# A change to a kernel

A Trainium2 kernel in Tile for eight cores. Each change is traced through the code before it is run; then its result is given, and at the end why.

## The inputs

From the reference program:

~~~python
D_MODEL = 1024
BATCH = 1
SEQ = 1024
DEPTH = 1
N_META = 16
D_MIX = D_MODEL
HEAD_DIM = 64
D_ATTN = D_MIX // 2
N_ATTN_HEADS = D_ATTN // HEAD_DIM
D_CONV = D_MIX - D_ATTN
N_CONV_GROUPS = D_CONV // HEAD_DIM
CONV_WIDTH = 3
D_FF = 4 * D_MODEL
Q_BLOCK = 128
EPS = 1e-5
NEG_INF = -1e30
D_IN_PROJ = 3 * D_ATTN + N_ATTN_HEADS + 3 * D_CONV
kernel_name = "hymba_fox_shortconv_block"
_drawn_inputs = setup_float32
def setup_float32(seed: int = 0) -> dict:
    key = jax.random.key(0)
    ks = jax.random.split(key, 14)
    f32 = jnp.float32
    x = jax.random.normal(ks[0], (BATCH, SEQ, D_MODEL), f32)
    meta_tokens = jax.random.normal(ks[1], (N_META, D_MODEL), f32)
    norm_mix_g = 1.0 + 0.02 * jax.random.normal(ks[2], (DEPTH, D_MODEL), f32)
    w_in = jax.random.normal(ks[3], (DEPTH, D_MODEL, D_IN_PROJ), f32) * D_MODEL ** -0.5
    b_f = (jnp.linspace(1.0, 6.0, N_ATTN_HEADS, dtype=f32)[None, :]
           + 0.1 * jax.random.normal(ks[4], (DEPTH, N_ATTN_HEADS), f32))
    conv_w = jax.random.normal(ks[5], (DEPTH, CONV_WIDTH, D_CONV), f32) * CONV_WIDTH ** -0.5
    out_norm_g = 1.0 + 0.02 * jax.random.normal(ks[6], (DEPTH, D_MIX), f32)
    w_out = jax.random.normal(ks[7], (DEPTH, D_MIX, D_MODEL), f32) * D_MIX ** -0.5
    norm_mlp_g = 1.0 + 0.02 * jax.random.normal(ks[8], (DEPTH, D_MODEL), f32)
    w_ff1 = jax.random.normal(ks[9], (DEPTH, D_MODEL, D_FF), f32) * D_MODEL ** -0.5
    w_ff2 = jax.random.normal(ks[10], (DEPTH, D_FF, D_MODEL), f32) * D_FF ** -0.5
    final_norm_g = 1.0 + 0.02 * jax.random.normal(ks[11], (D_MODEL,), f32)
    return {"x": x, "meta_tokens": meta_tokens, "norm_mix_g": norm_mix_g, "w_in": w_in,
            "b_f": b_f, "conv_w": conv_w, "out_norm_g": out_norm_g, "w_out": w_out,
            "norm_mlp_g": norm_mlp_g, "w_ff1": w_ff1, "w_ff2": w_ff2,
            "final_norm_g": final_norm_g}
def setup_float32(seed=0):
    import zlib
    import numpy as np
    out = dict(_drawn_inputs(seed))
    spreads = {}
    factors = {'out_norm_g': 3.647, 'norm_mlp_g': 3.935, 'final_norm_g': 2.827}
    for name, (base, spread) in spreads.items():
        noise = np.random.default_rng([zlib.crc32(name.encode()), seed]).standard_normal(out[name].shape)
        drawn = base * np.exp(spread * noise) if base else spread * noise
        out[name] = __import__('jax').numpy.asarray(drawn.astype(out[name].dtype))
    for name, factor in factors.items():
        out[name] = (out[name] * factor).astype(out[name].dtype)
    return out
def setup_inputs():
    return {k: jnp.asarray(v).astype(jnp.bfloat16) for k, v in setup_float32(0).items()}
~~~

## The kernel

This version passes the check below.

~~~python
from contextlib import ExitStack
import concourse.bass as bass
from concourse import mybir
from concourse.libnrt import PhysicalAddress, get_dma_mask_from_physical, logical_to_physical_core_id
BF = mybir.dt.bfloat16
F32 = mybir.dt.float32
ALU = mybir.AluOpType
ACTF = mybir.ActivationFunctionType
AX = mybir.AxisListType
NC = 8
RG = [list(range(NC))]
D = 1024
L = 1040
NM = 16
S = 1024
EPS = 1e-5
NEG = -1e30
def input_shard_spec():
    return {}
def kernel(tc, ins, outs):
    nc = tc.nc
    x, meta = ins["x"], ins["meta_tokens"]
    w_in, w_out = ins["w_in"], ins["w_out"]
    w1, w2 = ins["w_ff1"], ins["w_ff2"]
    out = outs[0]
    V, A, T, G, SY = nc.vector, nc.scalar, nc.tensor, nc.gpsimd, nc.sync
    pid = SY.partition_id()
    with (
        tc.manual_schedule(),
        tc.tile_pool(name="const", bufs=1) as cp,
        tc.tile_pool(name="psS", bufs=2, space=bass.MemoryType.PSUM) as pS,
        tc.tile_pool(name="psM", bufs=2, space=bass.MemoryType.PSUM) as pM,
        tc.tile_pool(name="psB", bufs=4, space=bass.MemoryType.PSUM) as pB,
        tc.tile_pool(name="wts", bufs=1) as wp,
        tc.tile_pool(name="mid", bufs=1) as mp,
    ):
        def pss(shape, dt=F32):
            return pS.tile(shape, dt, name="pss", tag="S")
        def psm(shape, dt=F32):
            return pM.tile(shape, dt, name="psm", tag="M")
        def psb(shape, dt=F32):
            return pB.tile(shape, dt, name="psb", tag="B")
        warm = cp.tile([128, 512], BF, name="warm")
        V.memset(warm[:], 1.0)
        epsf = cp.tile([128, 1], F32, name="epsf")
        V.memset(epsf[:], EPS)
        def rsq(o, i, scale, bias):
            A.activation(o, i, ACTF.Ln, scale=scale, bias=bias)
            A.activation(o, o, ACTF.Exp, scale=-0.5)
        A.preload_act_table_set("natural_log_exp_and_others")
        w1s = wp.tile([128, 8, 4096], BF, name="w1s")
        w2s = wp.tile([128, 16, 1024], BF, name="w2s")
        qT = mp.tile([128, S], BF, name="qT")
        kT = mp.tile([128, L], BF, name="kT")
        cS = mp.tile([128, L], BF, name="cS")
        cu = mp.tile([128, L], BF, name="cu")
        bS = mp.tile([128, S], BF, name="bS")
        vS = mp.tile([128, 9, 65], BF, name="vS")
        yT = [mp.tile([128, 512], BF, name=f"yT{h}") for h in range(2)]
        yall = [mp.tile([128, 8, 64], BF, name=f"yall{h}") for h in range(2)]
        xres = [mp.tile([128, 512], BF, name=f"xres{h}") for h in range(2)]
        h1 = [[mp.tile([128, 512], BF if h or not p else F32, name=f"h1{h}{p}") for p in range(2)] for h in range(2)]
        hnT = [mp.tile([128, 8, 64], BF, name=f"hnT{h}") for h in range(2)]
        gfin = mp.tile([128, 512], BF, name="gfin")
        aT = mp.tile([128, 2, 16, 128], BF, name="aT")
        gmix = cp.tile([128, 8], BF, name="gmix")
        gmlp = cp.tile([128, 8], BF, name="gmlp")
        gout = cp.tile([128, 1], BF, name="gout")
        bfb = cp.tile([128, 8], BF, name="bfb")
        cw = cp.tile([128, 3], BF, name="cw")
        wf = cp.tile([128, 8, 8], BF, name="wf")
        with (
            tc.tile_pool(name="early", bufs=1) as ep,
            tc.tile_pool(name="work", bufs=2) as kp,
            ExitStack() as stack,
        ):
            xTc = [ep.tile([128, 8, 256], BF, name=f"xT{c}") for c in range(4)]
            win = ep.tile([128, 8, 3, 128], BF, name="win")
            x0 = ep.tile([128, D], BF, name="x0")
            xm = ep.tile([16, D], BF, name="xm")
            xo = ep.tile([128, 8, 128], BF, name="xo")
            xmT = ep.tile([128, 8, 16], BF, name="xmT")
            vT = ep.tile([64, L], BF, name="vT")
            xn = [ep.tile([128, D], BF, name=f"xn{m}") for m in range(2)]
            wo = ep.tile([128, 8, 1024], BF, name="wo")
            def after(d, prev):
                tc.add_manual_dep(d.ins, prev.ins.name,
                                  mybir.DependencyInfo(mybir.DependencyClass.Sync, mybir.DependencyReason.DATA),
                                  reason="pace")
            wi = w_in[0].rearrange("(k p) e -> p k e", p=128)
            A.dma_start(out=gmix[:], in_=ins["norm_mix_g"][0].rearrange("(k p) -> p k", p=128))
            A.dma_start(out=xm[:], in_=meta[:, :])
            A.dma_start(out=bfb[:], in_=ins["b_f"][0:1, :].partition_broadcast(128).rearrange("p a b -> p (a b)"))
            SY.dma_start(out=x0[:], in_=x[0, bass.ds(pid * 128, 128), :])
            SY.dma_start(out=wf[:], in_=wi[:, :, 1536:1544])
            def load_win(s, b):
                return SY.dma_start(out=win[:, :, s, 64 * b:64 * b + 64], in_=wi[:, :, bass.ds(pid * 64 + 512 * s + 1544 * b, 64)])
            for s, b in ((0, 0), (0, 1), (1, 0), (1, 1), (2, 0)):
                load_win(s, b)
            queue = []
            def weights(out, in_):
                d = SY.dma_start(out=out, in_=in_)
                if len(queue) >= 4:
                    after(d, queue[-4])
                queue.append(d)
                return d
            w1r = w1[0].rearrange("(k p) f -> p k f", p=128)
            w2r = w2[0].rearrange("(k p) f -> p k f", p=128)
            def later_loads(trigger):
                d = load_win(2, 1)
                after(d, trigger)
                d = SY.dma_start(out=cw[64:128, :], in_=ins["conv_w"][0, :, bass.ds(pid * 64, 64)].rearrange("a p -> p a"))
                og = ins["out_norm_g"][0].rearrange("(p a) -> p a", a=1)
                SY.dma_start(out=gout[0:64, :], in_=og[bass.ds(pid * 64, 64), :])
                SY.dma_start(out=gout[64:128, :], in_=og[bass.ds(pid * 64 + 512, 64), :])
                wo_r = w_out[0].rearrange("(h c p) n -> h p c n", h=2, p=64)
                for c in range(0, 8, 2):
                    for b in range(2):
                        weights(wo[64 * b:64 * b + 64, c:c + 2, :], wo_r[b][:, c:c + 2, :])
                SY.dma_start(out=gmlp[:], in_=ins["norm_mlp_g"][0].rearrange("(k p) -> p k", p=128))
                for h in range(2):
                    for b in range(2):
                        SY.dma_start(out=xres[h][64 * b:64 * b + 64, :],
                                     in_=x[0, bass.ds(pid * 64 + 512 * h, 64), 512 * b:512 * b + 512])
                gf = ins["final_norm_g"].rearrange("(a d) -> a d", a=1)
                for b in range(2):
                    SY.dma_start(out=gfin[64 * b:64 * b + 64, :],
                                 in_=gf[:, 512 * b:512 * b + 512].partition_broadcast(64).rearrange("p a d -> p (a d)"))
                for g in range(4):
                    for b in range(2):
                        f0 = 512 * (g + 4 * b)
                        for k in range(0, 8, 2):
                            weights(w1s[:, k:k + 2, f0:f0 + 512], w1r[:, k:k + 2, f0:f0 + 512])
                for j in range(16):
                    weights(w2s[:, j:j + 1, :], w2r[:, j:j + 1, :])
            ident = cp.tile([128, 128], BF, name="ident")
            G.memset(ident[:], 0.0)
            G.affine_select(out=ident[:], in_=ident[:], compare_op=ALU.not_equal, fill=1.0,
                            base=0, pattern=[[-1, 128]], channel_multiplier=1)
            z = cp.tile([128, 2, 8], F32, name="z")
            G.memset(z[:], 1e4)
            G.memset(qT[64:128, :], 0.0)
            G.memset(kT[64:128, :], 0.0)
            G.memset(kT[96:97, :], 1.0)
            G.memset(vS[:, :, 64:65], 1.0)
            tri = cp.tile([128, 128], F32, name="tri")
            G.memset(tri[:], 1.0)
            G.affine_select(out=tri[:], in_=tri[:], compare_op=ALU.is_ge, fill=0.0,
                            base=0, pattern=[[1, 128]], channel_multiplier=-1)
            onesf = cp.tile([128, 128], F32, name="onesf")
            G.memset(onesf[:], 1.0)
            gmixf = cp.tile([128, 8], F32, name="gmixf")
            V.tensor_copy(gmixf[:], gmix[:])
            bff = cp.tile([128, 8], F32, name="bff")
            V.tensor_copy(bff[:], bfb[:])
            pref = cp.tile([128, 9], F32, name="pref")
            V.memset(pref[:, 0:1], 0.0)
            zr = mp.tile([128, 8, 2], F32, name="zr")
            cc = stack.enter_context(tc.collective(
                replica_groups=RG, sems=7,
                shared_outs=[t[:] for t in xTc] + [zr[:], yall[0][:], yall[1][:]]))
            def warm_up(n):
                pw = psb([128, 512])
                for _ in range(n):
                    T.matmul(pw[:], lhsT=warm[:, 0:128], rhs=warm[:], start=True, stop=True)
            ss = [kp.tile([128, 2], F32, name=f"ss{m}") for m in range(2)]
            rs = [kp.tile([128, 1], F32, name=f"rs{m}") for m in range(2)]
            rows = [(x0, 128), (xm, 16)]
            def squares(m):
                src, n = rows[m]
                ja = kp.tile([128, 512], BF, name=f"ja{m}", tag="jk")
                jv = kp.tile([128, 512], BF, name=f"jv{m}", tag="jk")
                A.activation(ja[:n, :], src[:n, 0:512], ACTF.Square, accum_out=ss[m][:n, 0:1])
                V.scalar_tensor_tensor(jv[:n, :], src[:n, 512:1024], 1.0, src[:n, 512:1024],
                                       op0=ALU.mult, op1=ALU.mult, accum_out=ss[m][:n, 1:2])
            def inv_rms(m):
                src, n = rows[m]
                V.tensor_tensor(rs[m][:n, :], ss[m][:n, 0:1], ss[m][:n, 1:2], op=ALU.add)
                rsq(rs[m][:n, :], rs[m][:n, :], 1.0 / D, epsf[:n, :])
            warm_up(13)
            squares(1)
            squares(0)
            inv_rms(0)
            for h in range(2):
                V.tensor_scalar(xn[0][:, 512 * h:512 * h + 512], x0[:, 512 * h:512 * h + 512], rs[0][:, 0:1], None, op0=ALU.mult)
            triggers = []
            for h in range(2):
                tp = psm([128, 4, 128], BF)
                for k in range(4):
                    T.transpose(tp[:, k, :], xn[0][:, 512 * h + 128 * k:512 * h + 128 * k + 128], ident[:])
                V.tensor_tensor(xo[:, 4 * h:4 * h + 2, :], tp[:, 0:2, :],
                                gmixf[:, 4 * h:4 * h + 2].unsqueeze(2).broadcast_to([128, 2, 128]), op=ALU.mult)
                for k in range(2, 4):
                    A.activation(xo[:, 4 * h + k, :], tp[:, k, :], ACTF.Copy, scale=gmixf[:, 4 * h + k:4 * h + k + 1])
            for c in range(4):
                inc = cc.remote_dma_broadcast_einops(
                    xTc[c][:], xo[:, 2 * c:2 * c + 2, :].rearrange("p k t -> p (k t)"),
                    remote_sem=cc.sems[c], repeat="R p f -> S p R f")
                triggers.append(cc.last_trigger)
            warm_up(10)
            inv_rms(1)
            V.tensor_scalar(xn[1][:16, :], xm[:, :], rs[1][:16, 0:1], None, op0=ALU.mult)
            tpm = psm([128, 8, 16], BF)
            for k in range(8):
                T.transpose(tpm[:, k, :], xn[1][:16, 128 * k:128 * k + 128], ident[:16, :16])
            V.tensor_tensor(xmT[:], tpm[:], gmixf[:].unsqueeze(2).broadcast_to([128, 8, 16]), op=ALU.mult)
            later_loads(triggers[1])
            pf = psm([128, 2, 8])
            for k in range(8):
                T.matmul(pf[:, 0, :], lhsT=xo[:, k, :], rhs=wf[:, k, :], start=k == 0, stop=k == 7)
            warm_up(2)
            for k in range(8):
                T.matmul(pf[:16, 1, :], lhsT=xmT[:, k, :], rhs=wf[:, k, :], start=k == 0, stop=k == 7)
            V.tensor_tensor(z[:, 0, :], pf[:, 0, :], bff[:], op=ALU.add)
            V.tensor_tensor(z[:16, 1, :], pf[:16, 1, :], bff[:16, :], op=ALU.add)
            ab = cp.tile([128, 2, 8], F32, name="ab")
            A.activation(ab[:], z[:], ACTF.Abs)
            A.activation(ab[:], ab[:], ACTF.Exp, scale=-1.0)
            A.activation(ab[:], ab[:], ACTF.Ln, bias=1.0)
            V.tensor_scalar(z[:], z[:], -1.0, 0.0, op0=ALU.mult, op1=ALU.max)
            nl = cp.tile([128, 8, 2], F32, name="nl")
            V.tensor_tensor(nl[:].rearrange("p s t -> p t s"), z[:], ab[:], op=ALU.add)
            incz = cc.remote_dma_broadcast_einops(zr[:], nl[:].rearrange("p s t -> p (s t)"),
                                                  remote_sem=cc.sems[4], rearrange="R p (S t) -> S p R t")
            for c in range(4):
                cc.wait_inc(cc.sems[c], inc, acquire=[xTc[c][:]])
            cc.wait_inc(cc.sems[4], incz, acquire=[zr[:]])
            maskq = cp.tile([128, 128], BF, name="maskq")
            G.memset(maskq[:], 0.0)
            G.affine_select(out=maskq[:], in_=maskq[:], compare_op=ALU.is_ge, fill=NEG,
                            base=0, pattern=[[-1, 128]], channel_multiplier=1)
            maskk = cp.tile([128, 128], BF, name="maskk")
            G.memset(maskk[:], 0.0)
            G.affine_select(out=maskk[:], in_=maskk[:], compare_op=ALU.is_ge, fill=NEG,
                            base=0, pattern=[[1, 128]], channel_multiplier=-1)
            G.memset(qT[64:67, :], 1.0)
            onesb = cp.tile([128, 64], BF, name="onesb")
            G.memset(onesb[:], 1.0)
            sqs = cp.tile([128, 1], F32, name="sqs")
            G.memset(sqs[:], 0.125)
            G.memset(sqs[64:65, :], EPS ** 0.5)
            nbias = cp.tile([128, 1], F32, name="nbias")
            G.memset(nbias[:], 0.0)
            G.memset(nbias[64:128, :], EPS)
            pairm = cp.tile([128, 128], F32, name="pairm")
            G.memset(pairm[:], 0.0)
            for b in (-64, 0, 64):
                G.affine_select(out=pairm[:], in_=pairm[:], compare_op=ALU.not_equal, fill=1.0,
                                base=b, pattern=[[-1, 128]], channel_multiplier=1)
            cwf = cp.tile([128, 3], F32, name="cwf")
            G.tensor_copy(cwf[64:128, :], cw[64:128, :])
            goutf = cp.tile([128, 1], F32, name="goutf")
            G.tensor_copy(goutf[:], gout[:])
            gmlpf = cp.tile([128, 8], F32, name="gmlpf")
            G.tensor_copy(gmlpf[:], gmlp[:])
            acc = [[psb([128, 512]) for h in range(2)] for s in range(2)] + [[pss([128, 512]) for h in range(2)]]
            def proj(c, s, h):
                for k in range(2):
                    T.matmul(acc[s][h][:].rearrange("p (r t) -> p r t", r=4), lhsT=win[:, 2 * c + k, s, :],
                             rhs=xTc[c][:, 4 * h:4 * h + 4, 128 * k:128 * k + 128],
                             start=c + k == 0, stop=c == 3 and k == 1)
            def proj_qk(c):
                for s in range(2):
                    for h in range(2):
                        proj(c, s, h)
            proj_qk(0)
            def proj_meta(ss):
                pmt = psm([128, 3, 16])
                for s in ss:
                    for k in range(8):
                        T.matmul(pmt[:, s, :], lhsT=win[:, k, s, :], rhs=xmT[:, k, :], start=k == 0, stop=k == 7)
                return pmt
            pmt = proj_meta([1])
            A.activation(kT[0:64, 0:16], pmt[0:64, 1, :], ACTF.Copy)
            V.tensor_copy(cS[64:128, 0:16], pmt[64:128, 1, :])
            proj_qk(1)
            proj_qk(2)
            nlf = cp.tile([128, 9], F32, name="nlf")
            V.tensor_copy(nlf[:, 0:1], zr[:, 0, 1:2])
            V.tensor_copy(nlf[:, 1:9], zr[:, :, 0])
            V.tensor_tensor_scan(pref[:, 1:9], onesf[:, 0:8], nlf[:, 0:8], 0.0, op0=ALU.mult, op1=ALU.add)
            pc = psm([128, 9])
            T.matmul(pc[:], lhsT=tri[:], rhs=nlf[:], start=True, stop=False)
            T.matmul(pc[:], lhsT=onesf[:], rhs=pref[:], start=False, stop=True)
            cum = cp.tile([128, 9], F32, name="cum")
            V.tensor_copy(cum[:], pc[:])
            csp = cp.tile([128, 9, 3], BF, name="csp")
            V.tensor_copy(csp[:, :, 0], cum[:])
            V.tensor_tensor(cum[:], cum[:], csp[:, :, 0], op=ALU.subtract)
            V.tensor_copy(csp[:, :, 1], cum[:])
            V.tensor_tensor(cum[:], cum[:], csp[:, :, 1], op=ALU.subtract)
            V.tensor_copy(csp[:, :, 2], cum[:])
            pmt = proj_meta([2])
            A.activation(vT[0:64, 0:16], pmt[0:64, 2, :], ACTF.Copy)
            V.tensor_tensor(cu[64:128, 0:16], pmt[64:128, 2, :], cS[64:128, 0:16], op=ALU.mult)
            proj(3, 0, 0)
            proj(3, 0, 1)
            pt = psm([128, 512])
            T.matmul(pt[64:67, 0:16], lhsT=csp[:16, 0, :], rhs=ident[:16, :16], start=True, stop=True)
            V.tensor_copy(kT[64:67, 0:16], pt[64:67, 0:16])
            for h in range(2):
                pt = psm([128, 512])
                for j in range(4):
                    T.matmul(pt[64:67, 128 * j:128 * j + 128], lhsT=csp[:, 1 + 4 * h + j, :], rhs=ident[:],
                             start=True, stop=True)
                if h == 0:
                    V.tensor_copy(kT[64:67, 16:528], pt[64:67, :])
                else:
                    A.activation(kT[64:67, 528:1040], pt[64:67, :], ACTF.Copy)
            nmx = cp.tile([128, 8, 3], F32, name="nmx")
            msp = cp.tile([128, 8], BF, name="msp")
            def neg_max(o, i):
                V.tensor_reduce(o, i, axis=AX.X, op=ALU.max, negate=True)
            def meta_max(h):
                pmm = psm([128, 4, 16])
                for i in range(4):
                    q0 = 512 * h + 128 * i
                    T.matmul(pmm[:, i, :], lhsT=qT[:, q0:q0 + 128], rhs=kT[:, 0:16], start=True, stop=True)
                neg_max(nmx[:, 4 * h:4 * h + 4, 1], pmm[:])
            def row_max(i):
                q = qT[:, 128 * i:128 * i + 128]
                nk = 128 * (i + 1)
                for lo in range(0, nk, 512):
                    ps = psm([128, 512]) if i < 4 else psb([128, 512])
                    n = min(512, nk - lo)
                    diag = lo + n == nk
                    T.matmul(ps[:, :n], lhsT=q, rhs=kT[:, 16 + lo:16 + lo + n], start=True, stop=not diag)
                    if diag:
                        T.matmul(ps[:, n - 128:n], lhsT=ident[:], rhs=maskq[:], start=False, stop=True)
                    neg_max(nmx[:, i, 0:1] if lo == 0 else nmx[:, i, 2:3], ps[:, :n])
            def max_join(h):
                V.tensor_reduce(msp[:, 4 * h:4 * h + 4], nmx[:, 4 * h:4 * h + 4, 0:2 + h], axis=AX.X, op=ALU.min)
            def max_rows(h):
                pt = psm([128, 512])
                for i in range(4):
                    T.matmul(pt[96:97, 128 * i:128 * i + 128], lhsT=msp[:, 4 * h + i:4 * h + i + 1], rhs=ident[:], start=True, stop=True)
                A.activation(qT[96:97, 512 * h:512 * h + 512], pt[96:97, :], ACTF.Copy)
            def v_tokens(h):
                pv = psm([128, 5, 64], BF)
                if h == 0:
                    T.transpose(pv[0:16, 0, :], vT[0:64, 0:16], ident[0:64, 0:64])
                for j in range(4):
                    c0 = 16 + 512 * h + 128 * j
                    T.transpose(pv[:, 1 + j, :], vT[0:64, c0:c0 + 128], ident[0:64, 0:64])
                if h == 0:
                    V.tensor_copy(vS[0:16, 0, 0:64], pv[0:16, 0, :])
                V.tensor_copy(vS[:, 1 + 4 * h:5 + 4 * h, 0:64], pv[:, 1:5, :])
            cs = slice(64, 128)
            t1 = [kp.tile([128, 512], BF, name=f"t1c{h}", bufs=1) for h in range(2)]
            t1g = [kp.tile([128, 512], F32, name=f"t1g{h}", bufs=1) for h in range(2)]
            t2c = [kp.tile([128, 512], BF, name=f"t2c{h}", bufs=1) for h in range(2)]
            def conv_vec(h, part):
                lo, t = 512 * h, t1[h][cs, :]
                if part == 0:
                    V.tensor_scalar(t, cu[cs, lo + 14:lo + 526], cwf[cs, 0:1], None, op0=ALU.mult)
                    V.scalar_tensor_tensor(t, cu[cs, lo + 15:lo + 527], cwf[cs, 1:2], t, op0=ALU.mult, op1=ALU.add)
                else:
                    V.scalar_tensor_tensor(t, cu[cs, lo + 16:lo + 528], cwf[cs, 2:3], t, op0=ALU.mult, op1=ALU.add)
                    V.tensor_tensor(t, t, bS[cs, lo:lo + 512], op=ALU.mult)
            def conv_sq(h):
                A.activation(t2c[h][cs, :], t1[h][cs, :], ACTF.Square, scale=0.125)
                G.tensor_scalar(t1g[h][cs, :], t1[h][cs, :], goutf[cs, 0:1], None, op0=ALU.mult)
            class Attend:
                def __init__(self, h):
                    self.h, self.q, self.n, self.p = h, 512 * h, 4 * h + 5, {}
                def geo(self, j):
                    if j == 0:
                        return 16, self.q, 0
                    return 128, max(self.q, 128 * (j - 1)), 16 + 128 * (j - 1)
                def s(self, j):
                    nk, q0, k0 = self.geo(j)
                    n = self.q + 512 - q0
                    diag = j > 4 * self.h
                    ps = psb([128, 512])
                    T.matmul(ps[:nk, :n], lhsT=kT[:, k0:k0 + nk], rhs=qT[:, q0:q0 + n], start=True, stop=not diag)
                    if diag:
                        T.matmul(ps[:, 0:128], lhsT=ident[:], rhs=maskk[:], start=False, stop=True)
                    p = kp.tile([128, 512], BF, name="p", bufs=3)
                    A.activation(p[:nk, :n], ps[:nk, :n], ACTF.Exp)
                    self.p[j] = p
                def pv(self, j):
                    if j == 0:
                        self.o = pss([65, 512])
                    nk, q0, _ = self.geo(j)
                    T.matmul(self.o[:, q0 - self.q:], lhsT=vS[:nk, j, :], rhs=self.p[j][:nk, :self.q + 512 - q0],
                             start=j == 0, stop=j == self.n - 1)
                def sq(self):
                    self.t2 = kp.tile([128, 512], BF, name="t2", tag="jk")
                    A.activation(self.t2[0:65, :], self.o[:], ACTF.Square, scale=sqs[0:65, 0:1])
                def norm_mm(self):
                    h = self.h
                    self.pn = pn = psm([128, 512])
                    T.matmul(pn[cs, :], lhsT=onesb[cs, :], rhs=t2c[h][cs, :], start=True, stop=True)
                    T.matmul(pn[0:64, :], lhsT=onesb[0:65, :], rhs=self.t2[0:65, :], start=True, stop=True)
                def norm(self):
                    h = self.h
                    rr = kp.tile([128, 512], F32, name="rr")
                    rsq(rr[:], self.pn[:], 1.0, nbias[:])
                    G.tensor_tensor(yT[h][cs, :], t1g[h][cs, :], rr[cs, :], op=ALU.mult)
                    V.scalar_tensor_tensor(yT[h][0:64, :], self.o[0:64, :], goutf[0:64, 0:1], rr[0:64, :], op0=ALU.mult, op1=ALU.mult)
            def share(h):
                inc = cc.remote_dma_broadcast_einops(yall[h][:], yT[h][:], remote_sem=cc.sems[5 + h],
                                                     rearrange="R p (S t) -> S p R t")
                cc.wait_inc(cc.sems[5 + h], inc, acquire=[yall[h][:]])
            def pair_sum(s):
                pp = psm([128, 1])
                T.matmul(pp[:], lhsT=pairm[:], rhs=s[:], start=True, stop=True)
                return pp
            acc2 = {}
            rms = {}
            class OutProj:
                def __init__(self, h):
                    self.h = h
                def mm(self):
                    h = self.h
                    po = acc2[h] = psb([128, 512])
                    if h:
                        for b in range(2):
                            T.matmul(po[64 * b:64 * b + 64, :], lhsT=ident[:, 64 * b:64 * b + 64], rhs=xres[h][:], start=True, stop=False)
                    for c in range(8):
                        for b in range(2):
                            T.matmul(po[64 * b:64 * b + 64, :], lhsT=yall[h][:, c, :],
                                     rhs=wo[:, c, 512 * b:512 * b + 512], start=c == 0 and h == 0, stop=c == 7)
                    self.hb = h1[h][0]
                    if h:
                        V.tensor_copy(self.hb[:], po[:])
                    else:
                        V.tensor_tensor(h1[0][1][:], po[:], xres[0][:], op=ALU.add)
                        V.tensor_copy(self.hb[:], h1[0][1][:])
                def sq(self):
                    h = self.h
                    hj = kp.tile([128, 512], BF, name="hj", tag="jk")
                    self.s1 = kp.tile([128, 1], F32, name="s1")
                    A.activation(hj[:], acc2[h][:] if h else h1[0][1][:], ACTF.Square, accum_out=self.s1[:])
                    if h:
                        V.tensor_tensor(h1[h][1][:], acc2[h][:], self.hb[:], op=ALU.subtract)
                def scale(self):
                    pp = pair_sum(self.s1)
                    rms[self.h] = mp.tile([128, 1], F32, name=f"r1{self.h}")
                    rsq(rms[self.h][:], pp[:], 1.0 / D, epsf[:])
                def turn(self):
                    tp = psm([128, 4, 2, 64], BF)
                    for s in range(4):
                        T.transpose(tp[:, s, :, :].rearrange("p b t -> p (b t)"), self.hb[:, 128 * s:128 * s + 128], ident[:])
                    for b in range(2):
                        V.tensor_tensor(hnT[self.h][:, 4 * b:4 * b + 4, :], tp[:, :, b, :],
                                        gmlpf[:, 4 * b:4 * b + 4].unsqueeze(2).broadcast_to([128, 4, 64]), op=ALU.mult)
            class Ff1:
                def __init__(self, h):
                    self.h, self.a = h, {}
                def mm(self, g, ks=range(8)):
                    if 0 in ks:
                        self.a[g] = pss([128, 512])
                    pf = self.a[g]
                    for k in ks:
                        for b in range(2):
                            T.matmul(pf[64 * b:64 * b + 64, :], lhsT=hnT[self.h][:, k, :],
                                     rhs=w1s[:, k, 512 * (g + 4 * b):512 * (g + 4 * b) + 512], start=k == 0, stop=k == 7)
                def act(self, g):
                    pf, s = self.a[g], rms[self.h][:, 0:1]
                    r = kp.tile([128, 512], F32, name="r", tag="rr")
                    A.activation(r[:], pf[:], ACTF.Relu, scale=s)
                    a = kp.tile([128, 512], BF, name="a")
                    V.scalar_tensor_tensor(a[:], pf[:], s, r[:], op0=ALU.mult, op1=ALU.mult)
                    self.a[g] = a
                def turn(self, g):
                    tp = psm([128, 4, 128], BF)
                    for s in range(4):
                        T.transpose(tp[:, s, :], self.a[g][:, 128 * s:128 * s + 128], ident[:])
                    A.activation(aT[:, :, 4 * g:4 * g + 4, 64 * self.h:64 * self.h + 64],
                                 tp[:].rearrange("p s (b t) -> p b s t", b=2), ACTF.Copy)
            def evac_k(h):
                V.tensor_copy(kT[0:64, 16 + 512 * h:528 + 512 * h], acc[1][h][0:64, :])
            def evac(h, what):
                c0 = 512 * h
                if what == "q":
                    A.activation(qT[0:64, c0:c0 + 512], acc[0][h][0:64, :], ACTF.Copy, scale=0.125)
                elif what == "k":
                    A.activation(kT[0:64, 16 + c0:528 + c0], acc[1][h][0:64, :], ACTF.Copy)
                elif what == "c":
                    A.activation(cS[64:128, 16 + c0:528 + c0], acc[1][h][64:128, :], ACTF.Copy)
                elif what == "b":
                    A.activation(bS[64:128, c0:c0 + 512], acc[0][h][64:128, :], ACTF.Copy)
                elif what == "v":
                    A.activation(vT[0:64, 16 + c0:528 + c0], acc[2][h][0:64, :], ACTF.Copy)
                else:
                    V.tensor_tensor(cu[64:128, 16 + c0:528 + c0], acc[2][h][64:128, :], cS[64:128, 16 + c0:528 + c0], op=ALU.mult)
            proj(3, 1, 0)
            evac(0, "q")
            proj(3, 1, 1)
            evac_k(0)
            evac(1, "q")
            proj(0, 2, 0)
            proj(1, 2, 0)
            meta_max(0)
            row_max(0)
            row_max(1)
            evac(1, "k")
            evac(0, "c")
            evac(0, "b")
            evac(1, "c")
            evac(1, "b")
            proj(2, 2, 0)
            row_max(2)
            proj(3, 2, 0)
            row_max(3)
            evac(0, "v")
            proj(0, 2, 1)
            max_join(0)
            evac(0, "u")
            proj(1, 2, 1)
            max_rows(0)
            meta_max(1)
            row_max(4)
            a0, a1 = Attend(0), Attend(1)
            a0.s(0)
            a0.s(1)
            a0.s(2)
            a0.s(3)
            conv_vec(0, 0)
            v_tokens(0)
            conv_vec(0, 1)
            a0.pv(0)
            a0.pv(1)
            a0.s(4)
            conv_sq(0)
            row_max(5)
            a0.pv(2)
            a0.pv(3)
            a0.pv(4)
            a0.sq()
            row_max(6)
            row_max(7)
            a0.norm_mm()
            max_join(1)
            proj(2, 2, 1)
            proj(3, 2, 1)
            a0.norm()
            max_rows(1)
            warm_up(3)
            share(0)
            evac(1, "u")
            a1.s(0)
            a1.s(1)
            a1.s(2)
            evac(1, "v")
            conv_vec(1, 0)
            conv_vec(1, 1)
            a1.pv(0)
            a1.s(3)
            a1.pv(1)
            v_tokens(1)
            a1.s(4)
            conv_sq(1)
            op = [OutProj(0), OutProj(1)]
            for j in range(2, 9):
                a1.pv(j)
                if j + 3 < 9:
                    a1.s(j + 3)
                if j == 5:
                    op[0].mm()
                if j == 8:
                    op[0].sq()
            a1.sq()
            op[0].turn()
            a1.norm_mm()
            a1.norm()
            share(1)
            f = [Ff1(0), Ff1(1)]
            f[0].mm(0)
            op[0].scale()
            f[0].act(0)
            f[0].mm(1)
            f[0].act(1)
            f[0].turn(0)
            f[0].mm(2)
            f[0].turn(1)
            f[0].act(2)
            op[1].mm()
            f[0].mm(3, range(4))
            op[1].turn()
            f[0].mm(3, range(4, 8))
            f[0].turn(2)
            f[0].act(3)
            op[1].sq()
            f[1].mm(0)
            f[0].turn(3)
            op[1].scale()
            f[1].act(0)
            for g in range(1, 4):
                f[1].mm(g)
                f[1].turn(g - 1)
                f[1].act(g)
            stack.close()
        with tc.tile_pool(name="late", bufs=1, reuse_waits="tile") as lp, tc.tile_pool(name="lwork", bufs=2) as kp:
            w2b = lp.tile([128, 16, 1024], BF, name="w2b")
            for j in range(16, 32):
                weights(w2b[:, j - 16:j - 15, :], w2r[:, j:j + 1, :])
            every = [lp.tile([128, 8, 512], BF, name=f"every{h}") for h in range(2)]
            for h in range(2):
                G.memset(every[h][:], 0.0)
            def w2f(f):
                return w2s[:, f, :] if f < 16 else w2b[:, f - 16, :]
            f2 = [psb([128, 512]) for h in range(2)]
            def resid():
                for p in range(2):
                    for b in range(2):
                        T.matmul(f2[1][64 * b:64 * b + 64, :], lhsT=ident[:, 64 * b:64 * b + 64], rhs=h1[1][p][:], start=p == 0, stop=False)
            def ff2(h, f):
                for b in range(2):
                    T.matmul(f2[h][64 * b:64 * b + 64, :], lhsT=aT[:, f // 16, f % 16, 64 * h:64 * h + 64],
                             rhs=w2f(f)[:, 512 * b:512 * b + 512], start=f == 0 and h == 0, stop=f == 31)
            with tc.collective(replica_groups=RG, sems=2, shared_outs=[every[0][:], every[1][:]]) as cc:
                s2 = {}
                h2 = {}
                def squares2(h):
                    s2[h] = kp.tile([128, 1], F32, name="s2")
                    h2[h] = f2[h]
                    if h == 0:
                        h2[0] = kp.tile([128, 512], F32, name="h20", bufs=1)
                        V.tensor_tensor(h2[0][:], f2[0][:], h1[0][1][:], op=ALU.add)
                    hj = kp.tile([128, 512], BF, name="hj2")
                    A.activation(hj[:], h2[h][:], ACTF.Square, accum_out=s2[h][:])
                def finish(h):
                    pp = pair_sum(s2[h])
                    r2 = kp.tile([128, 1], F32, name="r2")
                    rsq(r2[:], pp[:], 1.0 / D, epsf[:])
                    fin = kp.tile([128, 512], BF, name="fin")
                    V.scalar_tensor_tensor(fin[:], h2[h][:], r2[:, 0:1], gfin[:], op0=ALU.mult, op1=ALU.mult)
                    fins[h] = fin
                fins = {}
                def gather():
                    for arm in tc.SwitchCoreId([mybir.EngineType.Pool], n=512):
                        rank, first = arm.logical % NC, arm.logical - arm.logical % NC
                        phys = [logical_to_physical_core_id(first + r, arm.node_id_4, trn_type="TRN2") for r in range(NC)]
                        if rank:
                            to = PhysicalAddress.from_phys(phys[0])
                            for h in range(2):
                                cc.remote_dma(every[h][:, rank, :], fins[h][:], remote_sem=cc.sems[h], pid=to.pnc,
                                              routing_id=to.rid, dma_engine_mask=get_dma_mask_from_physical(phys[rank], phys[0]))
                        else:
                            cc.wait_entry_barrier(synchronizes=[every[0][:], every[1][:]])
                            total = sum(get_dma_mask_from_physical(p, phys[0]).bit_count() for p in phys[1:])
                            for h in range(2):
                                cc.wait_inc(cc.sems[h], total, acquire=[every[h][:]])
                def store(h):
                    for b in range(2):
                        o = out[0, 512 * h:512 * h + 512, 512 * b:512 * b + 512]
                        SY.dma_start(out=o[0:64, :], in_=fins[h][64 * b:64 * b + 64, :])
                    for b, eng in ((0, SY), (1, A if h else SY)):
                        o = out[0, 512 * h:512 * h + 512, 512 * b:512 * b + 512]
                        eng.dma_start(out=o[64:512, :].rearrange("(r t) d -> t r d", t=64),
                                      in_=every[h][64 * b:64 * b + 64, 1:8, :])
                resid()
                for j in range(24):
                    ff2(0, j)
                    if j == 5:
                        f[1].turn(3)
                for i in range(8):
                    ff2(0, 24 + i)
                    ff2(1, 2 * i)
                    ff2(1, 2 * i + 1)
                squares2(0)
                for j in range(16, 20):
                    ff2(1, j)
                finish(0)
                for j in range(20, 32):
                    ff2(1, j)
                squares2(1)
                finish(1)
                gather()
                store(0)
                store(1)
~~~

## The check

Each version is built for the chip and then run in the instruction-level simulator with its race detector on. The run must end, and the outputs must be finite and agree with the reference within bounds. A version can fail by a data race, a semaphore race, a deadlock, NaN or inf, wrong values, a read of memory that it has not written, or a refusal by the build. The simulator fills memory that was never written with NaN and refuses most reads of bytes that still belong to an earlier tile. Tile gives a tile its slot at its first write; tiles of one tag take their slots in the order in which the code first writes them, while other ready work may be reordered; a deadlock over slots is found when the kernel is built. The race detector takes semaphore waits and drains, with what follows from them, as order. Queue order serves between TensorE's matmuls and transposes, except in the row-tile case below; on another engine it does not order a compute instruction's write after an earlier compute instruction's read, whatever the distance. It also counts as data races, when nothing orders them, two engines on one PSUM bank and 32-partition quadrant, reads included; two matmuls from different row tiles of one tiling mode into one bank and quadrant; and two Pool instructions in which different Q7 cores both read or both write the same 16 partitions, the cores being counted from each operand's start partition. A wait on an engine's compute instruction covers its earlier compute instructions. Most reads of SBUF or PSUM bytes last written under another tensor's name are refused, padding included.

## Change 1, to the kernel above

~~~diff
--- before.py
+++ after.py
@@ -59,10 +59,11 @@
         yT = [mp.tile([128, 512], BF, name=f"yT{h}") for h in range(2)]
         yall = [mp.tile([128, 8, 64], BF, name=f"yall{h}") for h in range(2)]
         xres = [mp.tile([128, 512], BF, name=f"xres{h}") for h in range(2)]
-        h1 = [[mp.tile([128, 512], BF if h or not p else F32, name=f"h1{h}{p}") for p in range(2)] for h in range(2)]
+        hb = [mp.tile([128, 512], BF, name=f"hb{h}") for h in range(2)]
+        h1 = [mp.tile([128, 512], F32, name=f"h1{h}") for h in range(2)]
         hnT = [mp.tile([128, 8, 64], BF, name=f"hnT{h}") for h in range(2)]
         gfin = mp.tile([128, 512], BF, name="gfin")
-        aT = mp.tile([128, 2, 16, 128], BF, name="aT")
+        aT = mp.tile([128, 32, 128], BF, name="aT")
         gmix = cp.tile([128, 8], BF, name="gmix")
         gmlp = cp.tile([128, 8], BF, name="gmlp")
         gout = cp.tile([128, 1], BF, name="gout")
@@ -126,11 +127,9 @@
                 for b in range(2):
                     SY.dma_start(out=gfin[64 * b:64 * b + 64, :],
                                  in_=gf[:, 512 * b:512 * b + 512].partition_broadcast(64).rearrange("p a d -> p (a d)"))
-                for g in range(4):
-                    for b in range(2):
-                        f0 = 512 * (g + 4 * b)
-                        for k in range(0, 8, 2):
-                            weights(w1s[:, k:k + 2, f0:f0 + 512], w1r[:, k:k + 2, f0:f0 + 512])
+                for f0 in range(0, 4096, 512):
+                    for k in range(0, 8, 2):
+                        weights(w1s[:, k:k + 2, f0:f0 + 512], w1r[:, k:k + 2, f0:f0 + 512])
                 for j in range(16):
                     weights(w2s[:, j:j + 1, :], w2r[:, j:j + 1, :])
             ident = cp.tile([128, 128], BF, name="ident")
@@ -406,69 +405,53 @@
                 pp = psm([128, 1])
                 T.matmul(pp[:], lhsT=pairm[:], rhs=s[:], start=True, stop=True)
                 return pp
-            acc2 = {}
             rms = {}
             class OutProj:
                 def __init__(self, h):
                     self.h = h
                 def mm(self):
                     h = self.h
-                    po = acc2[h] = psb([128, 512])
-                    if h:
-                        for b in range(2):
-                            T.matmul(po[64 * b:64 * b + 64, :], lhsT=ident[:, 64 * b:64 * b + 64], rhs=xres[h][:], start=True, stop=False)
+                    self.o = po = psb([128, 512])
                     for c in range(8):
                         for b in range(2):
                             T.matmul(po[64 * b:64 * b + 64, :], lhsT=yall[h][:, c, :],
-                                     rhs=wo[:, c, 512 * b:512 * b + 512], start=c == 0 and h == 0, stop=c == 7)
-                    self.hb = h1[h][0]
-                    if h:
-                        V.tensor_copy(self.hb[:], po[:])
-                    else:
-                        V.tensor_tensor(h1[0][1][:], po[:], xres[0][:], op=ALU.add)
-                        V.tensor_copy(self.hb[:], h1[0][1][:])
+                                     rhs=wo[:, c, 512 * b:512 * b + 512], start=c == 0, stop=c == 7)
+                    for i in (0, 256):
+                        V.tensor_tensor(hb[h][:, i:i + 256], po[:, i:i + 256], xres[h][:, i:i + 256], op=ALU.add)
+                def turn(self):
+                    tp = psm([128, 4, 2, 64], BF)
+                    hv = hnT[self.h][:].rearrange("p (b s) t -> p s b t", b=2)
+                    gv = gmlpf[:].rearrange("p (b s) -> p s b", b=2)
+                    for i in (0, 2):
+                        for s in (i, i + 1):
+                            T.transpose(tp[:, s, :, :].rearrange("p b t -> p (b t)"), hb[self.h][:, 128 * s:128 * s + 128], ident[:])
+                        V.tensor_tensor(hv[:, i:i + 2], tp[:, i:i + 2],
+                                        gv[:, i:i + 2].unsqueeze(3).broadcast_to([128, 2, 2, 64]), op=ALU.mult)
                 def sq(self):
                     h = self.h
+                    V.tensor_tensor(h1[h][:], self.o[:], xres[h][:], op=ALU.add)
                     hj = kp.tile([128, 512], BF, name="hj", tag="jk")
                     self.s1 = kp.tile([128, 1], F32, name="s1")
-                    A.activation(hj[:], acc2[h][:] if h else h1[0][1][:], ACTF.Square, accum_out=self.s1[:])
-                    if h:
-                        V.tensor_tensor(h1[h][1][:], acc2[h][:], self.hb[:], op=ALU.subtract)
+                    A.activation(hj[:], h1[h][:], ACTF.Square, accum_out=self.s1[:])
                 def scale(self):
                     pp = pair_sum(self.s1)
-                    rms[self.h] = mp.tile([128, 1], F32, name=f"r1{self.h}")
-                    rsq(rms[self.h][:], pp[:], 1.0 / D, epsf[:])
-                def turn(self):
-                    tp = psm([128, 4, 2, 64], BF)
-                    for s in range(4):
-                        T.transpose(tp[:, s, :, :].rearrange("p b t -> p (b t)"), self.hb[:, 128 * s:128 * s + 128], ident[:])
-                    for b in range(2):
-                        V.tensor_tensor(hnT[self.h][:, 4 * b:4 * b + 4, :], tp[:, :, b, :],
-                                        gmlpf[:, 4 * b:4 * b + 4].unsqueeze(2).broadcast_to([128, 4, 64]), op=ALU.mult)
+                    r = rms[self.h] = mp.tile([128, 1], F32, name=f"r1{self.h}")
+                    A.activation(r[:], pp[:], ACTF.Ln, scale=1.0 / D, bias=epsf[:])
+                    A.activation(r[:], r[:], ACTF.Exp, scale=-1.0)
             class Ff1:
                 def __init__(self, h):
-                    self.h, self.a = h, {}
-                def mm(self, g, ks=range(8)):
-                    if 0 in ks:
-                        self.a[g] = pss([128, 512])
-                    pf = self.a[g]
-                    for k in ks:
-                        for b in range(2):
-                            T.matmul(pf[64 * b:64 * b + 64, :], lhsT=hnT[self.h][:, k, :],
-                                     rhs=w1s[:, k, 512 * (g + 4 * b):512 * (g + 4 * b) + 512], start=k == 0, stop=k == 7)
-                def act(self, g):
-                    pf, s = self.a[g], rms[self.h][:, 0:1]
-                    r = kp.tile([128, 512], F32, name="r", tag="rr")
-                    A.activation(r[:], pf[:], ACTF.Relu, scale=s)
-                    a = kp.tile([128, 512], BF, name="a")
-                    V.scalar_tensor_tensor(a[:], pf[:], s, r[:], op0=ALU.mult, op1=ALU.mult)
-                    self.a[g] = a
-                def turn(self, g):
-                    tp = psm([128, 4, 128], BF)
-                    for s in range(4):
-                        T.transpose(tp[:, s, :], self.a[g][:, 128 * s:128 * s + 128], ident[:])
-                    A.activation(aT[:, :, 4 * g:4 * g + 4, 64 * self.h:64 * self.h + 64],
-                                 tp[:].rearrange("p s (b t) -> p b s t", b=2), ACTF.Copy)
+                    self.h = h
+                def mm(self, g, fs=range(8)):
+                    if 0 in fs:
+                        self.p = pss([128, 8, 64])
+                    for f in fs:
+                        for k in range(8):
+                            f0 = 1024 * g + 128 * f
+                            T.matmul(self.p[:, f, :], lhsT=w1s[:, k, f0:f0 + 128], rhs=hnT[self.h][:, k, :], start=k == 0, stop=k == 7)
+                    if 7 in fs:
+                        r = kp.tile([128, 8, 64], F32, name="r", tag="rr")
+                        A.activation(r[:], self.p[:], ACTF.Relu)
+                        V.tensor_tensor(aT[:, 8 * g:8 * g + 8, 64 * self.h:64 * self.h + 64], self.p[:], r[:], op=ALU.mult)
             def evac_k(h):
                 V.tensor_copy(kT[0:64, 16 + 512 * h:528 + 512 * h], acc[1][h][0:64, :])
             def evac(h, what):
@@ -559,8 +542,6 @@
                     a1.s(j + 3)
                 if j == 5:
                     op[0].mm()
-                if j == 8:
-                    op[0].sq()
             a1.sq()
             op[0].turn()
             a1.norm_mm()
@@ -568,29 +549,19 @@
             share(1)
             f = [Ff1(0), Ff1(1)]
             f[0].mm(0)
+            op[0].sq()
+            f[0].mm(1)
             op[0].scale()
-            f[0].act(0)
-            f[0].mm(1)
-            f[0].act(1)
-            f[0].turn(0)
             f[0].mm(2)
-            f[0].turn(1)
-            f[0].act(2)
             op[1].mm()
             f[0].mm(3, range(4))
             op[1].turn()
             f[0].mm(3, range(4, 8))
-            f[0].turn(2)
-            f[0].act(3)
             op[1].sq()
             f[1].mm(0)
-            f[0].turn(3)
             op[1].scale()
-            f[1].act(0)
             for g in range(1, 4):
                 f[1].mm(g)
-                f[1].turn(g - 1)
-                f[1].act(g)
             stack.close()
         with tc.tile_pool(name="late", bufs=1, reuse_waits="tile") as lp, tc.tile_pool(name="lwork", bufs=2) as kp:
             w2b = lp.tile([128, 16, 1024], BF, name="w2b")
@@ -602,27 +573,25 @@
             def w2f(f):
                 return w2s[:, f, :] if f < 16 else w2b[:, f - 16, :]
             f2 = [psb([128, 512]) for h in range(2)]
-            def resid():
-                for p in range(2):
-                    for b in range(2):
-                        T.matmul(f2[1][64 * b:64 * b + 64, :], lhsT=ident[:, 64 * b:64 * b + 64], rhs=h1[1][p][:], start=p == 0, stop=False)
             def ff2(h, f):
                 for b in range(2):
-                    T.matmul(f2[h][64 * b:64 * b + 64, :], lhsT=aT[:, f // 16, f % 16, 64 * h:64 * h + 64],
-                             rhs=w2f(f)[:, 512 * b:512 * b + 512], start=f == 0 and h == 0, stop=f == 31)
+                    T.matmul(f2[h][64 * b:64 * b + 64, :], lhsT=aT[:, f, 64 * h:64 * h + 64],
+                             rhs=w2f(f)[:, 512 * b:512 * b + 512], start=f == 0, stop=f == 31)
             with tc.collective(replica_groups=RG, sems=2, shared_outs=[every[0][:], every[1][:]]) as cc:
                 s2 = {}
                 h2 = {}
                 def squares2(h):
-                    s2[h] = kp.tile([128, 1], F32, name="s2")
-                    h2[h] = f2[h]
-                    if h == 0:
-                        h2[0] = kp.tile([128, 512], F32, name="h20", bufs=1)
-                        V.tensor_tensor(h2[0][:], f2[0][:], h1[0][1][:], op=ALU.add)
+                    h2[h] = kp.tile([128, 512], F32, name="h2")
+                    s2[h] = kp.tile([128, 2], F32, name="s2")
                     hj = kp.tile([128, 512], BF, name="hj2")
-                    A.activation(hj[:], h2[h][:], ACTF.Square, accum_out=s2[h][:])
+                    for i in range(2):
+                        c = slice(256 * i, 256 * i + 256)
+                        V.scalar_tensor_tensor(h2[h][:, c], f2[h][:, c], rms[h][:, 0:1], h1[h][:, c], op0=ALU.mult, op1=ALU.add)
+                        A.activation(hj[:, c], h2[h][:, c], ACTF.Square, accum_out=s2[h][:, i:i + 1])
                 def finish(h):
-                    pp = pair_sum(s2[h])
+                    pp = psm([128, 1])
+                    for i in range(2):
+                        T.matmul(pp[:], lhsT=pairm[:], rhs=s2[h][:, i:i + 1], start=i == 0, stop=i == 1)
                     r2 = kp.tile([128, 1], F32, name="r2")
                     rsq(r2[:], pp[:], 1.0 / D, epsf[:])
                     fin = kp.tile([128, 512], BF, name="fin")
@@ -651,11 +620,8 @@
                         o = out[0, 512 * h:512 * h + 512, 512 * b:512 * b + 512]
                         eng.dma_start(out=o[64:512, :].rearrange("(r t) d -> t r d", t=64),
                                       in_=every[h][64 * b:64 * b + 64, 1:8, :])
-                resid()
                 for j in range(24):
                     ff2(0, j)
-                    if j == 5:
-                        f[1].turn(3)
                 for i in range(8):
                     ff2(0, 24 + i)
                     ff2(1, 2 * i)
~~~

### Trace

1. The diff, hunk by hunk.
 - `h1[h][p]` becomes `hb[h]` (BF) and `h1[h]` (F32). `aT` becomes `[128, 32, 128]`, with the same bytes.
 - `w1s` loads run in column order.
 - `OutProj`: no identity matmul; `hb` is formed in two halves; `turn` is split in two; `sq` writes `h1`; `scale` uses exponent −1.0.
 - `Ff1`: weights are now stationary, the output is `[128, 8, 64]` in tag S, and `act` and `turn` are gone.
 - Schedule: `op[0].sq()` moves behind `f[0].mm(0)`; the act/turn calls go.
 - `resid` goes; `ff2` starts at `f == 0` for both halves.
 - `squares2` and `finish` work in two column halves; `s2` is `[128, 2]`, and `h2` is F32 with two slots.
 - `resid()` and `f[1].turn(3)` leave the tail.

2. Space. The mid pool goes from 5120 to 6144 bytes for these tiles, while the work pool loses `a` (2 × 1024), so the early phase shrinks by 1 KiB. In the late phase `h2` grows by 2 KiB. There `wo`, `xTc` and the rest of early (about 51 KB) plus work (about 17 KB) give way to 48 KiB of late tiles plus about 8 KB of lwork, so the late phase is the smaller one. PSUM stays at 2+2+4 banks.

3. Algebra of the norm. Is exponent −1.0 a slip? Before, `a = (s·pf)·relu(s·pf) = s²·pf·relu(pf)` with s = (ms+eps)^-1/2. Now `aT` holds pf·relu(pf), and `r = exp(-ln(ms+eps))` is s². `squares2` computes `f2 * rms + h1`. Partition 64b+t of `f2` is token t, and `pair_sum` gives both halves the token's sum, so the scalar sits on the right row. The deferred factor is correct.

4. Indices of `Ff1.mm`. At g=0, f=0 the columns are 0..127 into `p[:, 0, :]`; at g=1, f=3, 1408..1535 into `aT[:, 11, ...]`; at g=3, f=7, 3968..4095 into `aT[:, 31, ...]`. Block 8g+f holds hidden rows 128(8g+f) onward, which `w2f(f)` multiplies as its f-th block. lhsT is `[128,128]`, rhs `[128,64]`, out `[128,64]`; all shapes agree.

5. Eight groups in one bank. `[128, 8, 64]` F32 is 2048 bytes, exactly one bank. Does `start=k == 0` of group f spoil group f−1? The Trainium skill's PSUM page says a first matmul clears bits, not data, over bank × quadrants. The k loop is innermost, so group f−1 has finished at k=7 and never accumulates again. The split call `range(4)`, `range(4, 8)` on `f[0].mm(3)` breaks between groups and keeps `self.p`, as no other `f[0].mm` comes between. All 512 columns are written before `if 7 in fs` reads them.

6. Readers of that bank. ScalarE writes `r` from `self.p`, then VectorE multiplies `self.p` by `r`: the second depends on the first through `r`, so the two reads cannot coincide. One operand is PSUM and one SBUF, which VectorE allows. The 8×64 output into `aT` has step 128, two free dims.

7. Tag S. First writes: acc, acc, a0.o, a1.o, f0.0, f0.1, f0.2, f0.3, f1.0 onwards. a1.o takes a0.o's slot, released at `a0.norm()`; f0.0 takes the second acc's, released by its `evac` calls; f0.1 takes a1.o's, released at `a1.norm()`; f0.2 takes f0.0's, released by its multiply. All releases are issued earlier. Tag "rr" alternates likewise, each tile 2048 bytes.

8. `turn`: T writes tp[0:2], V reads them, T writes tp[2:4] into the same bank. Is this a bank conflict? Tile's tracker serializes any same-bank pair of two engines within one tensor, so the second transposes wait for V's first multiply. That multiply needs only transposes 0 and 1, so there is no cycle. The 2-byte transposes write even, contiguous runs of 128.

9. Layout in `turn`. `hv[s, b, t]` is `hnT[4b+s, t]`; the transposed row at s gives feature 512b+128s+p = 128(4b+s)+p, matching the gain `gmlpf[:, 4b+s]`. Operand dims are partition plus (2, 2, 64). The ISA name s3s3d3 gives tensor_tensor three 3-D patterns; partitions travel as a separate channel count, so three free dims fit. i=0 and i=2 together fill k=0,1,4,5 and 2,3,6,7, covering all of `hnT`.

10. `OutProj.o` now lives until `sq`. Tag B order: s(7), s(8), op0, op1, f2[0], f2[1], four slots. op0 is allocated at j=5 after `a1.s(8)`; op1 takes an earlier score tile's slot, and f2[0], f2[1] follow s(7), s(8). None waits on something later. With the identity matmul gone, c == 0 carries start in both halves; b=0 and b=1 write quadrants 0-1 and 2-3, so neither clears the other's bits. `xres` enters through V instead.

11. Tag jk: the order becomes a0.t2, a1.t2, hj0, hj1. hj1 reuses a1.t2 after `norm_mm`, issued before it. Tag M: turn's tp, then pn, then pp; tp is freed by V's two multiplies and pn by the Ln, both ahead of their reusers.

12. Who writes `h1` and `rms` before `squares2`? `op[0].sq()` and `op[1].sq()` write `h1` whole, and both `scale()` calls write `rms`; these live in mp, which outlives stack.close(). No remaining line indexes `h1[..][..]` by pair or names `acc2`. `fins` and `gather` are unaffected.

13. `f2` start bits. Group b=0 of half 0 starts at f=0, and `f2[1]` starts at `ff2(1, 0)` on its own bank; b=0 and b=1 are disjoint quadrants. f runs 0..23 then 24..31 for half 0; 0..15, 16..19, 20..31 for half 1. Each stops at 31.

14. `squares2`: V reads PSUM `f2` and SBUF `h1`, and ScalarE reads only `h2`. Column i of `s2` is written by accumulator i, and both columns are then summed by two matmuls with start/stop at 0/1. `h2`, `s2` and `hj2` have two slots for two halves.

15. Removed waits: the old act/turn carried only their own data. `ff2` still waits on `aT` through V's writes.

16. Weighing: no fault followed from any step. The riskiest access is the split `turn`, with VectorE reading the bank that TensorE writes next; the same-tensor bank ordering closes it. The second risk is the three-free-dim tensor_tensor, which fits its pattern. The forecast is that the version passes.

Verdict before the run: it passes the check (chance of passing: 87 in 100).

### Result

The version passed the check.

## Why change 1 passed

A near version was refused by the build:

~~~text
AssertionError: scalar_tensor_tensor: in0 and in1 cannot both be in PSUM; an instruction reads at most one non-scalar input from PSUM (copy one to SBUF first)
~~~

From that version to this one:

~~~diff
--- before.py
+++ after.py
@@ -450,6 +450,7 @@
                             T.matmul(self.p[:, f, :], lhsT=w1s[:, k, f0:f0 + 128], rhs=hnT[self.h][:, k, :], start=k == 0, stop=k == 7)
                     if 7 in fs:
-                        V.scalar_tensor_tensor(aT[:, 8 * g:8 * g + 8, 64 * self.h:64 * self.h + 64], self.p[:], 0.0, self.p[:],
-                                               op0=ALU.max, op1=ALU.mult)
+                        r = kp.tile([128, 8, 64], F32, name="r", tag="rr")
+                        A.activation(r[:], self.p[:], ACTF.Relu)
+                        V.tensor_tensor(aT[:, 8 * g:8 * g + 8, 64 * self.h:64 * self.h + 64], self.p[:], r[:], op=ALU.mult)
             def evac_k(h):
                 V.tensor_copy(kT[0:64, 16 + 512 * h:528 + 512 * h], acc[1][h][0:64, :])
~~~

The easiest place to break was the new activation in `Ff1.mm`, which needs `self.p` twice: once inside the relu and once as the factor. `self.p` is a PSUM tile from `pss([128, 8, 64])`.

The near version fed it to one VectorE instruction as both tensor inputs, and the build refused it: "in0 and in1 cannot both be in PSUM". The rule comes from that message; the Trainium skill's PSUM page agrees, and adds that the chip reads the second such input as zeros without an error.

Here `A.activation(r[:], self.p[:], ACTF.Relu)` puts the relu in the SBUF tile `r`, so `V.tensor_tensor(..., self.p[:], r[:], op=ALU.mult)` has one PSUM input. Because that multiply needs `r`, it also follows ScalarE's read of the same bank, so the two engines do not meet there.

The rest holds as well. Each f group finishes its eight k steps before the next group's `start=k == 0` clears the bank's bits. The factor dropped from the activation returns once, as `exp(-ln(...))` in `rms`, applied in `squares2`.

The trace in hindsight. The forecast was right. Step 6 decided it: one PSUM and one SBUF input, with `r` ordering the two readers. Steps 3 and 5 close the deferred scale and the shared bank.

Step 2's count, recounted per partition, holds: old `h1` holds one F32 tile (2048) and three BF tiles (3072), 5120; new `hb` is 2048 and new `h1` 4096, together 6144. "`h2` grows by 2 KiB" is right too, from one F32 slot of 2048 bytes to two; the step only leaves unsaid that `s2` widens from 4 to 8 bytes of data a slot, which does not touch its conclusion.

Step 9 drew three free dims from a layout's name, which is partly a guess; the pass settles that the build and simulator accept it. Step 8's bank order is settled in the simulator only.

To carry over. When a VectorE instruction takes a PSUM tile as a tensor input twice, as in a fused relu-and-multiply, check that one of the two inputs has first been put in SBUF, and that this step also orders the two engines' reads of the bank.
